# Rework of the adaLN modulation dot products: batched finishing of modulation columns and a new spread of the work over the two halves and the output projection

A Trainium2 kernel in Tile, reviewed for correctness before it was run.

## The reference

~~~python
import jax, jax.numpy as jnp
from jax import lax
import numpy as np
D_MODEL = 1024
BATCH = 1
SEQ = 1024
DEPTH = 1
CHUNK = 128
GM_GROUPS = 8
GM_WIDTH = 512
GM_GROUP_DIM = GM_WIDTH // GM_GROUPS
N_HEADS = 8
N_KV_HEADS = 2
HEAD_DIM = 64
Q_PER_KV = N_HEADS // N_KV_HEADS
Q_WIDTH = N_HEADS * HEAD_DIM
KV_WIDTH = N_KV_HEADS * HEAD_DIM
WINDOW = 128
BLOCK = 128
N_BRANCH = 2
D_FF = ((-(-8 * D_MODEL // 3) + 255) // 256) * 256
IN_WIDTH = 2 * GM_WIDTH + Q_WIDTH + 2 * KV_WIDTH + N_BRANCH * D_MODEL
N_MOD = 6
EPS = 1e-6
NEG_INF = -1e30
kernel_name = "hybrid_gmlp_swa_alibi_adaln_encoder"
def rmsnorm(x, gain):
    xf = x.astype(jnp.float32)
    y = xf * lax.rsqrt(jnp.mean(xf * xf, axis=-1, keepdims=True) + EPS)
    return (y * gain.astype(jnp.float32)).astype(x.dtype)
def alibi_slopes():
    h = jnp.arange(1, N_HEADS + 1, dtype=jnp.float32)
    return jnp.exp2(-8.0 * h / N_HEADS)
def gmlp_branch(u, v, v_gain, w_s, b_s):
    b, s, _ = u.shape
    u = jax.nn.gelu(u)
    v = rmsnorm(jax.nn.gelu(v), v_gain)
    v = v.reshape(b, s // CHUNK, CHUNK, GM_GROUPS, GM_GROUP_DIM)
    mixed = jnp.einsum('gts,bnsgc->bntgc', w_s, v) + b_s.T[None, None, :, :, None]
    return u * mixed.reshape(b, s, GM_WIDTH)
def window_attention_branch(q, k, v, q_gain, k_gain, sink):
    b, s, _ = q.shape
    nb = s // BLOCK
    q = rmsnorm(q.reshape(b, s, N_HEADS, HEAD_DIM), q_gain)
    k = rmsnorm(k.reshape(b, s, N_KV_HEADS, HEAD_DIM), k_gain)
    v = v.reshape(b, s, N_KV_HEADS, HEAD_DIM)
    qb = q.reshape(b, nb, BLOCK, N_KV_HEADS, Q_PER_KV, HEAD_DIM)
    def band(t):
        tp = jnp.pad(t, ((0, 0), (BLOCK, BLOCK), (0, 0), (0, 0)))
        tp = tp.reshape(b, nb + 2, BLOCK, N_KV_HEADS, HEAD_DIM)
        return jnp.concatenate([tp[:, :-2], tp[:, 1:-1], tp[:, 2:]], axis=2)
    kb, vb = band(k), band(v)
    logits = jnp.einsum('bnqkgd,bnskd->bnkgqs', qb, kb).astype(jnp.float32) * (HEAD_DIM ** -0.5)
    qi = jnp.arange(BLOCK)[:, None]
    kj = jnp.arange(3 * BLOCK)[None, :]
    dist = jnp.abs(kj - BLOCK - qi)
    kpos = jnp.arange(nb)[:, None] * BLOCK - BLOCK + jnp.arange(3 * BLOCK)[None, :]
    valid = (dist <= WINDOW)[None] & ((kpos >= 0) & (kpos < s))[:, None, :]
    slopes = alibi_slopes().reshape(N_KV_HEADS, Q_PER_KV)
    bias = -slopes[:, :, None, None] * dist.astype(jnp.float32)[None, None]
    logits = jnp.where(valid[None, :, None, None], logits + bias[None, None], NEG_INF)
    sink_logit = jnp.broadcast_to(
        sink.astype(jnp.float32).reshape(1, 1, N_KV_HEADS, Q_PER_KV, 1, 1),
        logits.shape[:-1] + (1,))
    probs = jax.nn.softmax(jnp.concatenate([logits, sink_logit], axis=-1), axis=-1)[..., :-1]
    out = jnp.einsum('bnkgqs,bnskd->bnqkgd', probs.astype(vb.dtype), vb)
    return out.reshape(b, s, Q_WIDTH)
def hybrid_layer(x, c, w_ada, b_ada, norm1_g, w_in, gm_v_g, gm_w_s, gm_b_s,
                 q_norm_g, k_norm_g, attn_sink, w_a, w_b, w_o, norm2_g,
                 w_ffn_in, w_ffn_out):
    mod = jax.nn.silu(c) @ w_ada + b_ada
    sh1, sc1, gt1, sh2, sc2, gt2 = jnp.split(mod[:, None, :], N_MOD, axis=-1)
    h = rmsnorm(x, norm1_g) * (1.0 + sc1) + sh1
    z = h @ w_in
    cuts = np.cumsum([GM_WIDTH, GM_WIDTH, Q_WIDTH, KV_WIDTH, KV_WIDTH, D_MODEL]).tolist()
    u, v, q, k, va, gate_a, gate_b = jnp.split(z, cuts, axis=-1)
    a_out = gmlp_branch(u, v, gm_v_g, gm_w_s, gm_b_s) @ w_a
    b_out = window_attention_branch(q, k, va, q_norm_g, k_norm_g, attn_sink) @ w_b
    merged = jax.nn.sigmoid(gate_a) * a_out + jax.nn.sigmoid(gate_b) * b_out
    x = x + gt1 * (merged @ w_o)
    h2 = rmsnorm(x, norm2_g) * (1.0 + sc2) + sh2
    f_gate, f_up = jnp.split(h2 @ w_ffn_in, 2, axis=-1)
    x = x + gt2 * ((jax.nn.silu(f_gate) * f_up) @ w_ffn_out)
    return x
def setup_inputs(seed: int = 0) -> dict:
    key = jax.random.key(seed)
    ks = jax.random.split(key, 20)
    f32 = jnp.float32
    def nrm(k, shape, scale):
        return jax.random.normal(k, shape, f32) * scale
    def gain(k, shape):
        return 1.0 + 0.02 * jax.random.normal(k, shape, f32)
    L, D = DEPTH, D_MODEL
    return {
        "x": nrm(ks[0], (BATCH, SEQ, D), 1.0),
        "c": nrm(ks[1], (BATCH, D), 1.0),
        "w_ada": nrm(ks[2], (L, D, N_MOD * D), 0.5 * D ** -0.5),
        "b_ada": nrm(ks[3], (L, N_MOD * D), 0.02),
        "norm1_g": gain(ks[4], (L, D)),
        "w_in": nrm(ks[5], (L, D, IN_WIDTH), D ** -0.5),
        "gm_v_g": gain(ks[6], (L, GM_WIDTH)),
        "gm_w_s": nrm(ks[7], (L, GM_GROUPS, CHUNK, CHUNK), CHUNK ** -0.5),
        "gm_b_s": gain(ks[8], (L, GM_GROUPS, CHUNK)),
        "q_norm_g": gain(ks[9], (L, HEAD_DIM)),
        "k_norm_g": gain(ks[10], (L, HEAD_DIM)),
        "attn_sink": nrm(ks[11], (L, N_HEADS), 0.5),
        "w_a": nrm(ks[12], (L, GM_WIDTH, D), GM_WIDTH ** -0.5),
        "w_b": nrm(ks[13], (L, Q_WIDTH, D), Q_WIDTH ** -0.5),
        "w_o": nrm(ks[14], (L, D, D), D ** -0.5),
        "norm2_g": gain(ks[15], (L, D)),
        "w_ffn_in": nrm(ks[16], (L, D, 2 * D_FF), D ** -0.5),
        "w_ffn_out": nrm(ks[17], (L, D_FF, D), D_FF ** -0.5),
    }
def reference(x, c, w_ada, b_ada, norm1_g, w_in, gm_v_g, gm_w_s, gm_b_s,
              q_norm_g, k_norm_g, attn_sink, w_a, w_b, w_o, norm2_g,
              w_ffn_in, w_ffn_out):
    for l in range(DEPTH):
        x = hybrid_layer(x, c, w_ada[l], b_ada[l], norm1_g[l], w_in[l], gm_v_g[l],
                         gm_w_s[l], gm_b_s[l], q_norm_g[l], k_norm_g[l], attn_sink[l],
                         w_a[l], w_b[l], w_o[l], norm2_g[l], w_ffn_in[l], w_ffn_out[l])
    return x
_drawn_inputs = setup_inputs
def setup_inputs(seed=0):
    import zlib
    import numpy as np
    out = dict(_drawn_inputs(seed))
    spreads = {}
    factors = {'b_ada': 2.792,
     'norm1_g': 8.0,
     'gm_v_g': 8.0,
     'gm_b_s': 8.0,
     'q_norm_g': 8.0,
     'k_norm_g': 8.0,
     'attn_sink': 8.0,
     'norm2_g': 8.0}
    for name, (base, spread) in spreads.items():
        noise = np.random.default_rng([zlib.crc32(name.encode()), seed]).standard_normal(out[name].shape)
        drawn = base * np.exp(spread * noise) if base else spread * noise
        out[name] = __import__('jax').numpy.asarray(drawn.astype(out[name].dtype))
    for name, factor in factors.items():
        out[name] = (out[name] * factor).astype(out[name].dtype)
    return out
~~~

## The kernel before

This version passed the check below.

Parts that the change does not touch are left out, as marked.

~~~python
from contextlib import ExitStack
import concourse.bass as bass
import concourse.tile as tile
from concourse import mybir
from concourse.masks import make_identity
from concourse._compat import with_exitstack
F32 = mybir.dt.float32
F32R = mybir.dt.float32r
BF16 = mybir.dt.bfloat16
AF = mybir.ActivationFunctionType
ALU = mybir.AluOpType
AX = mybir.AxisListType
PSUM = bass.MemoryType.PSUM
P = 128
D = 1024
S = 1024
KT = D // P
HALF = 512
NT = HALF // P
NB = S // P
GW = 512
GROUPS = 8
HD = 64
NH = 8
NKV = 2
QPK = NH // NKV
DFF = 2816
NF = DFF // P
EPS = 1e-6
NEG = -1e30
UNIT = 1024
FA, FB, FC = 2, 1, 4
PLAIN_GATES = 2
# ... lines 34 to 56 left out
):
# ... lines 58 to 70 left out
    V, A, G, T = (Engine(e) for e in (nc.vector, nc.scalar, nc.gpsimd, nc.tensor))
    pool = lambda name, bufs=1, **kw: tc.tile_pool(name=name, bufs=bufs, **kw)
# ... lines 73 to 78 left out
    dram = ctx.enter_context(tc.tile_pool(name="dram", bufs=1, space=bass.MemoryType.DRAM))
# ... lines 80 to 84 left out
    def mm_bank():
        return psum.tile([P, 512], F32, tag="mm", name=nm("mm"))
    def at_bank():
        return psum.tile([P, 512], F32, tag="at", name=nm("at"))
    def tmp(dt=F32):
        return t2.tile([P, 512], dt, tag="t2", name=nm("t2"))
    def stream(tag):
        return t2.tile([P, 512], F32, tag=tag, name=nm(tag), bufs=2)
    def midt(dt, shape):
        return mid.tile([P, 2048], dt, tag="mid", name=nm("mid")).rearrange(
            "p (a b) -> p a b", a=shape
        )
    def hid():
        return hpool.tile([P, 2048], F32R, tag="h", name=nm("h")).rearrange(
            "p (a b) -> p a b", a=4
        )
    def sm(n, name):
        return small.tile([P, n], F32, tag=name, name=nm(name))
    def load(dst, src):
        tc.keep_in_program_order(nc.sync.dma_start(dst, src))
    def store(dst, src):
        nc.gpsimd.dma_start(dst, src)
    def after(ins, prev):
        if prev is not None:
            tc.add_manual_dep(
# ... lines 110 to 113 left out
    def raw_unit(src):
        r = wpool.tile([P, UNIT], F32, tag="raw", name=nm("raw"))
        load(r, src)
        return r
    def unit(src, eng=None, raw=None):
        r = raw if raw is not None else raw_unit(src)
        h = wpool.tile([P, UNIT], F32R, tag="wh", name=nm("wh"))
        l = wpool.tile([P, UNIT], F32R, tag="wl", name=nm("wl"))
# ... lines 122 to 128 left out
    ident = const.tile([P, P], F32, tag="ident", name="ident")
    make_identity(nc, ident)
    identr = const.tile([P, P], F32R, tag="identr", name="identr")
    V.tensor_copy(identr, ident)
    ones = const.tile([P, P], F32, tag="ones", name="ones")
    V.memset(ones, 1.0)
    zeros = const.tile([P, P], F32R, tag="zeros", name="zeros")
    V.tensor_scalar(zeros, ones, 0.0, None, op0=ALU.mult)
    nhalf = const.tile([P, 16], F32, tag="nhalf", name="nhalf")
    V.memset(nhalf, -0.5)
    epsc = const.tile([P, 1], F32, tag="epsc", name="epsc")
    V.memset(epsc, EPS)
    cc = const.tile([P, 72], F32, tag="cc", name="cc")
    bada, g1c, g2c, bsT = cc[:, :48], cc[:, 48:56], cc[:, 56:64], cc[:, 64:72]
    base = const.tile([P, 48], F32, tag="base", name="base")
    def load_cond():
        crow = wpool.tile([P, UNIT], F32, tag="raw", name="crow")[0:1, :]
        load(crow, c.unsqueeze(0))
        load(cc, cols)
        return crow
    def silu_rows(crow):
# ... lines 150 to 152 left out
        return pcs
    def silu_cond(pcs):
        for i, pc in enumerate(pcs):
            A.activation(silu_c[:, i * 512 : (i + 1) * 512], pc, AF.Silu)
    mod = const.tile([P, 48], F32, tag="mod", name="mod")
    acc_mod = const.tile([P, 48], F32, tag="acc_mod", name="acc_mod")
    SH1, SC1, GT1, SH2, SC2, GT2 = (8 * i for i in range(6))
    def ada_base():
        for sc, g in ((SC1, g1c), (SC2, g2c)):
            V.scalar_tensor_tensor(out=base[:, sc : sc + 8], in0=bada[:, sc : sc + 8], scalar=1.0,
                                   in1=g, op0=ALU.add, op1=ALU.mult)
        V.tensor_scalar(base[:, GT1:SH2], bada[:, GT1:SH2], 0.5, None, op0=ALU.mult)
    def ada_dot(r, col, cast=None, row=None):
        c1 = slice(col, col + 1)
        V.scalar_tensor_tensor(
            out=r, in0=r, scalar=1.0, in1=silu_c if row is None else row, op0=ALU.mult, op1=ALU.mult,
            accum_out=acc_mod[:, c1],
        )
        if cast is not None:
            A.copy(*cast)
        factor, added = 1.0, bada
        if GT1 <= col < SH2:
            factor, added = 0.5, base
        for sc, g in ((SC1, g1c), (SC2, g2c)):
            if sc <= col < sc + 8:
                factor, added = g[:, col - sc : col - sc + 1], base
        A.activation(mod[:, c1], acc_mod[:, c1], AF.Identity, bias=added[:, c1], scale=factor)
    def ada_pair(k):
        r = midt(F32, 2)
        if k > 1:
            load(r.rearrange("p a b -> p (a b)"), w_ada1[k])
        else:
            for i in range(2):
                load(r[:, i, :], w_ada1[k, :, i * D : (i + 1) * D])
        return r
    x1d = dram.tile([D, S], F32, tag="x1d", name="x1d")
    hd = dram.tile([2, D, HALF], F32, tag="hd", name="hd")
    cd = dram.tile([P, D], F32, tag="cd", name="cd")
    pd = dram.tile([2, KT, 2, P, HALF], F32, tag="pd", name="pd")
    md = dram.tile([2, PLAIN_GATES * P, HALF], F32, tag="md", name="md")
    NP = NF // 2
    wS = dram.tile([NP, P, 4 * HALF], F32, tag="wS", name="wS")
    tA = dram.tile([NP, P, 4 * HALF], F32, tag="tA", name="tA")
    tB = dram.tile([NP, P, 4 * HALF], F32, tag="tB", name="tB")
# ... lines 197 to 199 left out
    silu_c = apool.tile([P, D], F32, tag="silu_c", name="silu_c")
    rows = apool.tile([P, GW + 2 * HD + NH], F32, tag="rows", name="rows")
    vgain, gq, gk = rows[:, :GW], rows[:, GW : GW + HD], rows[:, GW + HD : GW + 2 * HD]
    sinkb = rows[:, GW + 2 * HD :]
    gqk = apool.tile([P, HD], F32, tag="gqk", name="gqk")
    nsink = apool.tile([P, NH], F32, tag="nsink", name="nsink")
    bias = apool.tile([P, NH, 384], BF16, tag="bias", name="bias")
    def attention_constants():
        load(rows, rowv.partition_broadcast(P))
        tc.keep_in_program_order(V.scalar_tensor_tensor(
            out=gqk, in0=gq, scalar=HD ** -0.5, in1=gk, op0=ALU.mult, op1=ALU.mult))
        V.tensor_scalar(nsink, sinkb, -1.0, None, op0=ALU.mult)
    def bias_base():
        d0, d1 = tmp()[:, :384], tmp()[:, :384]
        G.iota(d0, pattern=[[1, 384]], base=-P, channel_multiplier=-1,
               allow_small_or_imprecise_dtypes=True)
        V.tensor_scalar(d1, d0, -1.0, None, op0=ALU.mult)
# ... lines 217 to 225 left out
    kbuf = apool.tile([P, 2, NKV, 5 * P], F32R, tag="kbuf", name="kbuf")
# ... lines 227 to 246 left out
    def ss_tile():
        return small.tile([P, 640], F32, tag="ss", name=nm("ss"), bufs=1)
    rcol = [const.tile([P, 5], F32, tag=f"rcol{i}", name=f"rcol{i}") for i in range(4)]
# ... lines 250 to 256 left out
    def modulate(src, rb, k, sc, sh, hH, hL, dst):
        shift = mod[:, sh + k : sh + k + 1]
        V.scalar_tensor_tensor(out=dst, in0=src, scalar=mod[:, sc + k : sc + k + 1], in1=rb,
                               op0=ALU.mult, op1=ALU.mult)
# ... lines 261 to 282 left out
    def v_tile(ps):
        vt = attp.tile([P, 2, P], F32R, tag="vt", name=nm("vt"), bufs=5)
# ... lines 285 to 318 left out
    def q_split(q):
        q3 = q.rearrange("p (h d) -> p h d", d=HD)
        out = []
        for g in range(2):
            qg = q3[:, g * 4 : g * 4 + 4, :]
            qhl = attp.tile([P, 512], F32R, tag="pt", name=nm("qhl"), bufs=6)
# ... lines 325 to 340 left out
    def scores(b, koff, kv, qs):
        lo, nsb, c0 = window(b, koff)
        n = nsb * P
        kc = slice(lo * P, lo * P + n)
        nmx = sm(QPK, "nmx")
        lbs = []
        for j in range(QPK):
# ... lines 348 to 351 left out
            lb = attp.tile([P, 384], F32, tag="lb", name=nm("lb"), bufs=8)[:, :n]
            V.tensor_tensor_reduce(
                out=lb, in0=ps[:, :n], in1=bias[:, h, c0 : c0 + n], op0=ALU.add,
                op1=ALU.min, scale=-1.0, scalar=nsink[:, h : h + 1], accum_out=nmx[:, j : j + 1],
            )
            lbs.append(lb)
        return lbs, nmx, sm(QPK, "es")
    def exps(lbs, nmx, es, kv):
        V.tensor_tensor(es, sinkb[:, kv * QPK : (kv + 1) * QPK], nmx, op=ALU.add)
        den = sm(QPK, "den")
        for j in range(QPK):
            act[0] = after(A.activation(lbs[j], lbs[j], AF.Exp, bias=nmx[:, j : j + 1], scale=-1.0,
                                        accum_out=den[:, j : j + 1]), act[0])
        act[0] = after(A.activation(es, es, AF.Exp), act[0])
        return den
# ... lines 367 to 371 left out
    def transposed(lbs):
        pts = []
        for c in range(0, lbs[0].shape[-1], P):
# ... lines 375 to 377 left out
            pH = attp.tile([P, 512], F32R, tag="pt", name=nm("pH"), bufs=6)
            pL = attp.tile([P, 512], F32R, tag="pt", name=nm("pL"), bufs=6)
# ... lines 380 to 382 left out
    def values(b, koff, kv, pts, vts, i, oH, oL):
        lo = window(b, koff)[0]
        po = at_bank()
        for sb, pt in enumerate(pts):
            vt = vts[lo + sb]
            for e in range(2):
                T.matmul(po, vt[:, kv, :], pt[e], start=sb + e == 0,
                         stop=sb == len(pts) - 1 and e == 1)
        rows = slice(kv * HD, (kv + 1) * HD)
        rest = slice((1 - kv) * HD, (2 - kv) * HD)
        o = stream("xs")[rows, :]
        A.copy(o, po[rest, :])
        V.tensor_tensor(o, po[rows, :], o, op=ALU.add)
        cols = slice(i * P, (i + 1) * P)
        split(o.rearrange("p (j t) -> p j t", t=P), oH[rows, :, cols], oL[rows, :, cols], G)
    EARLY = 6
# ... lines 399 to 401 left out
    def open_ffn():
# ... lines 403 to 405 left out
        for part in range(2):
            t = fp.tile([P, 2048], F32R, tag=f"b22{'hl'[part]}", name=nm("first"))
            firsts[part] = t
    def first_unit(i):
        r = raw_unit(w_gate[EARLY - 2 + i])
        h, l = (firsts[p][:, i * UNIT : (i + 1) * UNIT] for p in range(2))
        A.copy(h, r)
        V.tensor_tensor(l, r, h.bitcast(F32), op=ALU.subtract)
        return h, l
    halo_v = {}
    x1B = []
    h2 = [None, None]
    h2m = []
    h_next = []
    early = []
    sums = []
    ada_queue = [b + i for b in (GT1, SC2, SH2) for i in range(8)]
    def ada_next(n):
        for _ in range(n):
            if ada_queue:
                col = ada_queue.pop(0)
                ada_dot(raw_unit(w_ada2[col - GT1]), col)
    ada_loaded = []
    def ada_load():
        r = midt(F32, 2)
        for i in range(2):
            if ada_queue:
                col = ada_queue.pop(0)
                load(r[:, i, :], w_ada2[col - GT1])
                ada_loaded.append((r[:, i, :], col))
    def x_rows(hf, k):
        return xT[k * P : (k + 1) * P, hf * HALF : (hf + 1) * HALF]
    def half(hf):
        base = hf * NT
        koff = 0 if hf == 0 else NT - 1
        if hf == 0:
            in_order[0] = True
            xt = [midt(F32, 1) for _ in range(3)]
            xt = [xt[k // 3][:, 0, k % 3 * 640 : (k % 3 + 1) * 640] for k in range(KT)]
            hl4 = midt(F32R, 16)
            base_bias = bias_base()
            A.activation(sm(QPK, "es"), ones[:, :QPK], AF.Silu)
# ... lines 448 to 451 left out
            for k in range(KT):
                load(xt[k], xT[k * P : (k + 1) * P, :640])
            r = ada_pair(0)
            wq0, wk0 = raw_unit(w_q[0]), raw_unit(w_kv[0])
            cond = silu_rows(crow)
            total = at_bank()
            open_bank(total, identr, zeros)
            keep_going(total, identr, zeros, 18)
            ss = ss_tile()
            sqs = [midt(F32, 1)[:, 0, :] for _ in range(3)]
            for k in range(KT):
                sq = sqs[k // 3][:, k % 3 * 640 : (k % 3 + 1) * 640]
# ... lines 464 to 467 left out
                if k == 1:
                    silu_cond(cond)
            for i in range(NT + 1):
                T.matmul(total[:, i : i + 1], ss[:, i * P : (i + 1) * P], ones[:, 0:1], start=False,
# ... lines 472 to 474 left out
            wq, wk = ([wpool.tile([P, UNIT], F32R, tag=x, name=nm(x)) for x in ("wh", "wl")]
                      for _ in range(2))
            ada_dot(r[:, 0, :], SC1, (wq[0], wq0))
            V.reciprocal(rcol[0], root)
            ada_dot(r[:, 1, :], SH1)
            kbk = [at_bank() for _ in range(2)]
            open_bank(kbk[0], identr, zeros)
# ... lines 482 to 496 left out
        for k in range(KT):
            if hf == 0:
                x = xt[k]
                h4 = hl4[:, k, :]
                sh = mod[:, SH1 + k : SH1 + k + 1]
                if k < KT - 1:
                    r = ada_pair(k + 1)
                for cs in ((slice(0, HALF), slice(HALF, 640)) if k == 0 else (slice(0, 640),)):
                    V.scalar_tensor_tensor(
                        out=x[:, cs], in0=x[:, cs], scalar=mod[:, SC1 + k : SC1 + k + 1],
                        in1=rp[cs.start > 0] if k == 0 else rb, op0=ALU.mult, op1=ALU.mult)
                A.activation(hH[k // 4][:, k % 4, :], x[:, :HALF], AF.Identity, bias=sh)
# ... lines 509 to 527 left out
                if src is not None:
                    raw = raw_unit(src)
                    w_next = [wpool.tile([P, UNIT], F32R, tag=x, name=nm(x)) for x in ("wh", "wl")]
                cast = (w_next[0], raw) if src is not None else None
                if 0 < k < KT - 1:
                    ada_dot(r[:, 0, :], SC1 + k + 1, cast)
                V.scalar_tensor_tensor(out=hL[k // 4][:, k % 4, :], in0=x[:, :HALF], scalar=sh,
                                       in1=hH[k // 4][:, k % 4, :].bitcast(F32),
                                       op0=ALU.add, op1=ALU.subtract)
                if k == 0:
                    ada_dot(r[:, 0, :], SC1 + k + 1)
                if k < KT - 1:
                    ada_dot(r[:, 1, :], SH1 + k + 1)
                if src is not None:
                    lows.append((w_next, raw))
                    if k == 4:
                        wk = w_next
                    else:
                        wq_next = w_next
            elif k == 0:
                wq, wk = early.pop(0), early.pop(0)
            if hf == 1:
                if k in (0, 2, 4):
                    wq_raw = raw_unit(w_q[k // 2 + 1])
                if k == 2:
                    wk_raw = raw_unit(w_kv[1])
                if k == 4:
                    wk = unit(None, V, wk_raw)
                if k in (1, 3, 5):
                    wq_next = unit(None, V, wq_raw)
                for _ in range((0, 2, 3, 1, 2, 3, 3, 0)[k]):
                    ada_dot(*ada_loaded.pop(0))
                for _ in range((2, 1, 1, 1, 1, 1, 0, 0)[k]):
                    ada_load()
            sts = [(hH[k // 4][:, k % 4, t * P : (t + 1) * P], hL[k // 4][:, k % 4, t * P : (t + 1) * P])
                   for t in range(NT)]
            ksts = sts + [(hl4[:, k, :], hl4[:, KT + k, :])] if hf == 0 else sts[1:]
            oq, ok = (k % 2) * 512, (k % 4) * 256
            q_parts = [(qps[t], sts[t], wq, oq, 512, True, True) for t in range(NT)]
            k_parts = [(kps[t], ksts[t], wk, ok, 256, hf == 1 or t == 4, hf == 1 or t % 2 or t == 4)
                   for t in range(nkv)]
            for group in ((q_parts, k_parts) if hf == 1 and k == 4 else (q_parts + k_parts,)):
                if hf == 0:
                    if k == 4:
                        passes, late = [(e, q_parts) for e in range(3)], [(e, k_parts) for e in range(3)]
# ... lines 573 to 578 left out
                for e, part in passes:
                    for ps, st, w, o, n, first, last in part:
                        for e1 in ((0, 1) if e is None else (e,)):
                            T.matmul(ps, st[e1 // 2], w[e1 % 2][:, o : o + n],
                                     start=k + e1 == 0 and first,
# ... lines 584 to 587 left out
        if hf == 0:
# ... lines 589 to 591 left out
            attention_constants()
            store(cd, silu_c)
        vts = {}
        if hf == 1:
            G.tensor_copy(kbuf[:, :, :, 0 : 2 * P], kbuf[:, :, :, 3 * P : 5 * P].bitcast(F32))
            vts[0], vts[1] = halo_v[3], halo_v[4]
        qs = [midt(F32R, 16), midt(F32R, 16)]
        wvs = [unit(w_v[0], V)]
        in_order[0] = True
        qraw = midt(F32, 4)
        for t in range(NT):
            (V.tensor_copy if t % 2 else A.copy)(qraw[:, t, :], qps[t])
        kraw, banks = [], []
        for b in range(3):
            w = 512 if hf == 0 and b < 2 else 256
            r = attp.tile([P, 512], F32, tag="pt", name=nm("kraw"), bufs=6)
# ... lines 608 to 610 left out
        def v_product(k):
            wv = wvs[k // 2]
            o = (k % 2) * 512
            for t in range(NT):
                cols = slice(t * P, (t + 1) * P)
                mm3(vps[t], (hH[k // 4][:, k % 4, cols], hL[k // 4][:, k % 4, cols]),
                     (wv[0][:, o : o + 512], wv[1][:, o : o + 512]), k == 0, k == KT - 1)
# ... lines 618 to 623 left out
        def prepare(eng=G):
            if srcs:
                units.append(unit(srcs.pop(0), eng))
        def begin_unit():
            r = raw_unit(srcs.pop(0))
            h, l = (wpool.tile([P, UNIT], F32R, tag=x, name=nm(x)) for x in ("wh", "wl"))
            A.copy(h, r)
# ... lines 631 to 636 left out
        def gate_part(wg, pg, ks):
            for k in ks:
                kc = slice(k * P, (k + 1) * P)
                mm3(pg, (wg[0][:, kc], wg[1][:, kc]),
                    (hH[k // 4][:, k % 4, :], hL[k // 4][:, k % 4, :]), k == 0, k == KT - 1)
# ... lines 642 to 645 left out
        def u_filler(k, ts):
            wu = units[k // 2]
            if not ups:
                ups.extend(mm_bank() for _ in range(NT))
            o = (k % 2) * 512
# ... lines 651 to 684 left out
        kdt = mid.tile([P, 2048], F32, tag="mid", name=nm("kd")).rearrange(
# ... lines 686 to 733 left out
        for s in range(nw):
# ... lines 735 to 744 left out
            if s == nw - 1:
                for vg in vgs:
                    act[0] = after(A.activation(vg, vg, AF.Gelu_apprx_tanh), act[0])
                for t, vg in enumerate(vgs[:3]):
                    V.tensor_tensor_reduce(
                        out=stream("hs"), in0=vg, in1=vg, op0=ALU.mult, op1=ALU.add,
                        scale=1.0, scalar=0.0, accum_out=vr[:, t : t + 1])
            if s:
                i, kv = work[s - 1]
                values(base + i, koff, kv, pts, vts, i, oH, oL)
            if s == nw - 1:
                A.activation(stream("hs"), vgs[3], AF.Square, accum_out=vr[:, 3:])
                for vg in vgs[:2]:
                    V.tensor_tensor(vg, vg, vgain, op=ALU.mult)
# ... lines 759 to 766 left out
        for t, vg in enumerate(vgs):
            cs = slice(t * HD, (t + 1) * HD)
            v3 = vg.rearrange("p (g d) -> p g d", d=HD)
            A.activation(vH[:, :, cs], v3, AF.Identity, scale=vr[:, t : t + 1])
# ... lines 771 to 776 left out
        i, kv = work[-1]
        values(base + i, koff, kv, pts, vts, i, oH, oL)
        fill(99)
        prepare()
        ws = units[8]
        for gp in range(GROUPS // 2):
            pg = at_bank()
            for e in range(2):
                g = 2 * gp + e
                wc = slice(g * P, (g + 1) * P)
                mm3(pg[:, e * 256 : (e + 1) * 256], (ws[0][:, wc], ws[1][:, wc]),
                    (vH[:, g, :], vL[:, g, :]), True, True)
# ... lines 789 to 795 left out
        def gate_act(pg):
            sg = tmp()
            A.activation(sg, pg, AF.Tanh, scale=0.5)
            return sg
        sgs = [gate_act(pg) for pg in gates0]
        prepare()
        for ct in range(4):
            pt = at_bank()
            for t in range(NT):
                T.transpose(pt[:, t * P : (t + 1) * P], ut[:, t, ct * P : (ct + 1) * P], ident)
            split(pt, gH[:, ct, :], gL[:, ct, :])
        if hf == 1:
            assert not ada_queue
            open_ffn()
            tokens_begin()
        wabs = units[9:11]
        in_order[0] = True
        for d in range(KT):
            if hf == 1 or d < 2:
                in_order[0] = True
            if d + 2 < KT and hf == 0:
                wabs.append(unit(w_ab[d + 2]))
            elif d + 2 < KT:
                raw = raw_unit(w_ab[d + 2])
                wabs.append(wtiles())
                A.copy(wabs[-1][0], raw)
# ... lines 822 to 831 left out
            if hf == 1 and d < 2:
                for t, h, q in tokens_raw[2 * d : 2 * d + 2]:
                    load(t, hd[h, q * HALF : (q + 1) * HALF, :].rearrange("(a p) t -> p a t", p=P))
            wab = wabs[d]
            ms = []
            for j, (o, br) in enumerate(((512, (oH, oL)), (0, (gH, gL)))):
                pb = mm_bank()
                for k in range(4):
                    kc = slice(o + k * P, o + (k + 1) * P)
                    mm3(pb, (wab[0][:, kc], wab[1][:, kc]),
                        (br[0][:, k, :], br[1][:, k, :]), k == 0, k == 3)
# ... lines 843 to 846 left out
                if d < PLAIN_GATES:
                    sg = sgs.pop(0)
                    V.scalar_tensor_tensor(out=sg, in0=sg, scalar=1.0, in1=pb, op0=ALU.add, op1=ALU.mult)
                    ms.append(sg)
# ... lines 851 to 865 left out
            if d < 4:
                if d == 0:
                    ssn = ss_tile()[:, :HALF]
                    xs = [midt(F32, 4), midt(F32, 4)]
                    for q in range(2):
                        load(xs[q], xT[q * HALF : (q + 1) * HALF, HALF:].rearrange("(a p) t -> p a t", p=P))
                for k in (2 * d, 2 * d + 1):
                    in_order[0] = k == 0
                    sumsq(xs[k // 4][:, k % 4, :], k == 0, ssn)
                    in_order[0] = False
            if d == 4:
                h_next.extend([[hid(), hid()], [hid(), hid()]])
            if d > 1:
                ada_next(4 if d < 4 else 2 if d == 4 else 0)
            if d > 4:
                for k in ((0, 1), (2, 3, 4), (5, 6, 7))[d - 5]:
                    xk = xs[k // 4][:, k % 4, :]
                    hi, lo = (t[k // 4][:, k % 4, :] for t in h_next)
                    modulate(xk, rb, k, SC1, SH1, hi, lo, xk)
                    store(hd[1, k * P : (k + 1) * P, :], xk)
        in_order[0] = False
        return hH, hL
    Q = HALF
    def fpt(name):
        return fps[0].tile([P, 2048], F32R, tag=name, name=nm(name)).rearrange("p (a b) -> p a b", a=4)
    def split_low(src, h, l):
# ... lines 892 to 899 left out
    def wtiles(n=UNIT):
        h = wpool.tile([P, UNIT], F32R, tag="wh", name=nm("wh"))
        l = wpool.tile([P, UNIT], F32R, tag="wl", name=nm("wl"))
# ... lines 903 to 905 left out
    def tokens_begin():
        x0, x1, m0, m1 = (midt(F32, 4) for _ in range(4))
        tokens_raw.extend(((m0, 1, 0), (x0, 0, 0), (x1, 0, 1), (m1, 1, 1)))
        shift = lambda k: mod[:, SH1 + k : SH1 + k + 1]
        (t1h, t1l), (t2h, t2l), (b22h, b22l) = ((fpt(f"{n}h"), fpt(f"{n}l")) for n in ("tt1", "tt2", "b22"))
        gblk.update(T1=(t1h, t1l), T2=(t2h, t2l), B22=(b22h, b22l))
# ... lines 912 to 926 left out
        def t34_split(name, m, k):
            if k == 0:
                gblk[name] = (midt(F32R, 4), midt(F32R, 4))
            A.copy(gblk[name][0][:, k, :], m[:, k, :])
        def b22_low(k):
# ... lines 932 to 950 left out
    def run_tokens(n):
        for _ in range(n):
            if tokens:
                tokens.pop(0)()
    GD = range(PLAIN_GATES, KT)
    ga_raw, gb_raw, gunits = {}, {}, {}
    gsum = []
    def load_ga(d):
        if d < KT:
            ga_raw[d] = raw_unit(w_ga[d])
    def load_gb(d):
        if d < KT:
            gb_raw[d] = raw_unit(w_gb[d])
    def gate_sums(d, u):
        if d < KT:
            if not gsum:
                gsum.append(fps[0].tile([P, UNIT], F32, tag="ru", name="gsum"))
# ... lines 968 to 987 left out
    STEPS = ((0, 0, "B11", "a", True), (0, 1, "B21", "b", True), (1, 0, "T2", "a", False),
# ... lines 989 to 998 left out
    def gate_products(hH, hL):
# ... lines 1000 to 1016 left out
        for d in GD:
            banks = {}
            for i, (u, part, t, b, first) in enumerate(STEPS):
# ... lines 1020 to 1067 left out
                if (d, i) == (GD[0], 5):
                    for hf in range(2):
                        merged.append([midt(F32, 4), midt(F32, 4)])
                        pool_dma(merged[hf][0][:, :PLAIN_GATES, :],
                                 md[hf].rearrange("(a p) t -> p a t", p=P))
# ... lines 1073 to 1088 left out
        in_order[0] = False
        return (mH, mL), merged[1]
    wo_units = []
    def out_projection(hf, m, m_next):
        mH, mL = m
        if hf == 1:
            h2[0] = [[hid(), hid()], [hid(), hid()]]
            dst = h2[0]
            x1B.extend([midt(F32, 4), midt(F32, 4)])
            h2m.extend([midt(F32, 4), midt(F32, 4)])
        else:
            out = [[midt(F32R, 4), midt(F32R, 4)] for _ in range(2)]
        ss = ss_tile()[:, :HALF]
        def second_norm(k):
            xk = stream("hs")
            load(xk, x1d[k * P : (k + 1) * P, :HALF])
            hi, lo = (t[k // 4][:, k % 4, :] for t in dst)
            modulate(xk, rb, k, SC2, SH2, hi, lo, h2m[k // 4][:, k % 4, :])
        for d in range(KT):
            wo = wo_units.pop(0)
            if d + 2 < KT:
                wo_units.append(unit(w_o[d + 2]))
            elif hf == 0:
                wo_units.append(unit(w_o[d + 2 - KT]))
            elif d == KT - 1:
                raw1 = raw_unit(w_gate[1])
                raw2.append(raw_unit(w_gate[2]))
            if hf == 1 and d == 6:
                early.append(unit(w_gate[0], V))
# ... lines 1118 to 1120 left out
            xr = stream("xs")
            load(xr, x_rows(hf, d))
            pw = mm_bank()
            for k in range(KT):
                kc = slice(k * P, (k + 1) * P)
                mm3(pw, (wo[0][:, kc], wo[1][:, kc]),
                    (mH[k // 4][:, k % 4, :], mL[k // 4][:, k % 4, :]), k == 0, k == KT - 1)
            if hf == 1:
                if d == 0:
                    col_rstd(sums[0], NT, rcol[2])
                elif d == 1:
                    rb = spread(rcol[2], NT)
                for k in ((), (0,), (1, 2), (3,), (4, 5), (6,), (7,), ())[d]:
                    second_norm(k)
            else:
                split(m_next[d // 4][:, d % 4, :], out[0][d // 4][:, d % 4, :],
                      out[1][d // 4][:, d % 4, :])
            x1 = tmp() if hf == 0 else x1B[d // 4][:, d % 4, :]
            V.scalar_tensor_tensor(out=x1, in0=pw, scalar=mod[:, GT1 + d : GT1 + d + 1], in1=xr,
                                   op0=ALU.mult, op1=ALU.add)
            sumsq(x1, d == 0, ss)
            store(x1d[d * P : (d + 1) * P, hf * HALF : (hf + 1) * HALF], x1)
            if hf == 1 and d == KT - 1:
                early.append(unit(None, V, raw1))
        in_order[0] = False
        sums.append(ss)
        if hf == 0:
            return out
# ... lines 1149 to 1155 left out
    RG, RU, U = {}, {}, {}
    def gate_raw(f):
        r = wpool.tile([P, UNIT], F32, tag="raw", name=nm("raw"))
# ... lines 1159 to 1188 left out
    BLK = {"B11": B11, "B21": B21, "T1": T1, "T2": T2}
# ... lines 1190 to 1196 left out
    def plain_row(f):
        o = banks[f, "x"] = at_bank()
        w = U[f, 3]
        for part, t in enumerate((B11, B21)):
            for k in range(4):
                ks = slice(part * Q + k * P, part * Q + (k + 1) * P)
                for j, (p, q) in enumerate(((0, 0), (0, 1), (1, 0))):
                    T.matmul(o, w[p][:, ks], t[q][:, k, :], start=part + k + j == 0,
                             stop=part == 1 and k == 3 and j == 2)
    def hidden_tiles(f):
        e, t = divmod(f, 2)
        if e not in hidden:
            hidden[e] = [mid.tile([P, 2048], F32, tag="mid", name=nm("hid"))]
# ... lines 1210 to 1247 left out
    def hidden_sums(f):
        e, t = divmod(f, 2)
        if t == 0:
            hidden[e].append(mid.tile([P, 2048], F32, tag="mid", name=nm("hid")))
# ... lines 1252 to 1265 left out
    def load_out(e):
        wo_raw[e] = mid.tile([P, 2048], F32, tag="mid", name=nm("wo"))
# ... lines 1268 to 1277 left out
    SHA = lambda k: mod[:, SH2 + k : SH2 + k + 1]
    chain = []
    def scaled(x, k, col, rb):
        V.scalar_tensor_tensor(out=x[:, k, :], in0=x[:, k, :], scalar=mod[:, SC2 + col : SC2 + col + 1],
                               in1=rb, op0=ALU.mult, op1=ALU.mult)
# ... lines 1283 to 1335 left out
    PLAIN = ((0, 3),)
# ... lines 1337 to 1351 left out
    OUT = (
# ... lines 1353 to 1363 left out
    def fetch(n):
        if n < len(work):
            i, e = work[n]
            if outp:
                r = outp[0].tile([P, UNIT], F32, tag="raw2", name=nm("raw2"))
            else:
                r = wpool.tile([P, UNIT], F32, tag="raw", name=nm("raw"))
# ... lines 1371 to 1373 left out
    def split_step(n):
        if n < len(work):
            if n % 5 < 3:
                ready[n] = wtiles()
            else:
                ready[n] = [outp[0].tile([P, UNIT], F32R, tag=f"o{x}", name=nm(f"o{x}"), bufs=2)
                            for x in "hl"]
            split2(raws[n], *ready[n])
    with tc.manual_schedule():
        U[4, 0], U[5, 0], U[0, 0], U[1, 0] = early
        buf = mid.tile([P, 2048], F32, tag="mid", name=nm("ws"))
        ws, ups = buf[:, :UNIT], (buf[:, UNIT:], fp.tile([P, UNIT], F32, tag="ru", name="ru"))
# ... lines 1386 to 1466 left out
        acc = [[None, None], [None, None]]
        c1, e7, e4 = (midt(F32, 4) for _ in range(3))
        def load_acc(q, hf):
            acc[q][hf] = midt(F32, 4)
            pool_dma(acc[q][hf], x1d[q * HALF : (q + 1) * HALF, hf * HALF : (hf + 1) * HALF]
                .rearrange("(a p) t -> p a t", p=P))
        def put(q, hf, d, cs=slice(0, Q)):
            (dma if (q, hf) == (0, 1) else pool_dma)(
                outT[(4 * q + d) * P : (4 * q + d + 1) * P, hf * HALF + cs.start : hf * HALF + cs.stop],
                acc[q][hf][:, d, cs])
        def finish(i, d, bank, cs=slice(0, Q)):
            gt = mod[:, GT2 + d : GT2 + d + 1]
            if i == 0:
                A.copy(c1[:, d, :], bank)
# ... lines 1481 to 1498 left out
        def finish_rest(i, d):
            if i == 3:
                o = acc[0][1][:, d, :]
                V.scalar_tensor_tensor(out=o, in0=c1[:, d, :], scalar=mod[:, GT2 + d : GT2 + d + 1],
                                       in1=o, op0=ALU.mult, op1=ALU.add)
            elif i == 5:
# ... lines 1505 to 1512 left out
        ngt = sm(4, "ngt")
        cond = midt(F32, 2)[:, 0, :]
        gt2 = []
        def step_mm(n, d, cs=slice(0, Q)):
            i, e = work[n]
            _, _, b, first = OUT[i]
            w = ready[n]
            ds, ts = slice(d * P, (d + 1) * P), slice(Q + cs.start, Q + cs.stop)
            for j, (p, q) in enumerate(((0, 0), (0, 1), (1, 0))):
                T.matmul(sets[b][d][:, cs], w[p][:, ds], w[q][:, ts], start=first and e + j == 0,
                         stop=e == NP - 1 and j == 2, skip_group_check=True)
        sets = {}
        for n, (i, e) in enumerate(work):
# ... lines 1526 to 1532 left out
            elif last:
                halves = (slice(0, 256), slice(256, 512))
                for d in range(4):
                    for cs in halves if d == 3 else (slice(0, Q),):
                        for m in (n - 1, n):
                            step_mm(m, d, cs)
            if e < NP - 1:
                split_step(n + 4)
            fetch(n + 12)
            if n == 6:
                dma(cond, cd)
            if 8 <= n < 24 and n % 2 == 0:
                r = wpool.tile([P, UNIT], F32, tag="raw", name=nm("raw"))
                dma(r, w_ada2[GT2 - GT1 + n // 2 - 4])
                gt2.append(r)
            if n > 11 and n % 2 == 0 and gt2:
                ada_dot(gt2.pop(0), GT2 + n // 2 - 6, row=cond)
                if n == 26:
                    V.tensor_scalar(ngt, mod[:, GT2 + 4 : GT2 + 8], -1.0, None, op0=ALU.mult)
            if n in (8, 24, 40, 52):
                m = (8, 24, 40, 52).index(n)
                load_acc(m // 2, m % 2)
            if e == NP - 1:
                for d in range(3 if last else 4):
                    finish(i, d, sets[b][d])
                split_step(n + 4)
            if last:
                for cs in halves:
                    finish(i, 3, sets[b][3], cs)
# ... lines 1562 to 1565 left out
def _layout(inputs):
# ... lines 1567 to 1570 left out
    def tm(w, kk):
        k, n = w.shape
        return w.reshape(k // 128 // kk, kk, 128, n).transpose(0, 2, 1, 3).reshape(-1, 128, kk * n)
    def col(v):
        return v.reshape(-1, 128).T
    a = {k: np.asarray(v) for k, v in inputs.items()}
# ... lines 1577 to 1582 left out
    out = {
        "xT": xt,
        "c": a["c"][0],
        "cols": np.concatenate([col(a["b_ada"][0]), col(a["norm1_g"][0]), col(a["norm2_g"][0]),
                                a["gm_b_s"][0].T], axis=1),
        "rowv": np.concatenate([a["gm_v_g"][0], a["q_norm_g"][0], a["k_norm_g"][0],
                                a["attn_sink"][0]]),
        "w_ada1": ada[[1, 0]].transpose(1, 2, 0, 3).reshape(8, 128, 2048),
        "w_ada2": ada[2:].reshape(32, 128, 1024),
        "w_u": tm(w_in[:, 0:512], 2),
        "w_v": tm(w_in[:, 512:1024], 2),
# ... lines 1594 to 1605 left out
def kernel(**inputs):
# ... lines 1607 to 1613 left out
    for name, a in _layout(inputs).items():
        arrays[f"in_{name}_dram"] = a
        args.append(nc.dram_tensor(f"in_{name}_dram", a.shape, _mybir.dt.from_np(a.dtype), kind="ExternalInput").ap())
    args.append(nc.dram_tensor("out_0_dram", (1024, 1024), _mybir.dt.float32, kind="ExternalOutput").ap())
# ... lines 1618 to 1623 left out
~~~

## The change

The change takes the per-column ScalarE finishing step out of the later modulation columns. Each column's dot product only fills `acc_mod`, and one or two VectorE operations finish a whole block of eight columns in `mod`. The 24 queued columns are spread more evenly: four in the first half, twelve in the second half's projection loop, and the last eight in the first output projection, which reloads the silu row from `cd`. The final GT2 block in the FFN output phase uses the same helper.

~~~diff
--- before.py
+++ after.py
@@ -161,12 +161,12 @@
         for sc, g in ((SC1, g1c), (SC2, g2c)):
             V.scalar_tensor_tensor(out=base[:, sc : sc + 8], in0=bada[:, sc : sc + 8], scalar=1.0,
                                    in1=g, op0=ALU.add, op1=ALU.mult)
         V.tensor_scalar(base[:, GT1:SH2], bada[:, GT1:SH2], 0.5, None, op0=ALU.mult)
-    def ada_dot(r, col, cast=None, row=None):
+    def ada_dot(r, col, cast=None):
         c1 = slice(col, col + 1)
         V.scalar_tensor_tensor(
-            out=r, in0=r, scalar=1.0, in1=silu_c if row is None else row, op0=ALU.mult, op1=ALU.mult,
+            out=r, in0=r, scalar=1.0, in1=silu_c, op0=ALU.mult, op1=ALU.mult,
             accum_out=acc_mod[:, c1],
         )
         if cast is not None:
             A.copy(*cast)
@@ -419,21 +419,32 @@
     h_next = []
     early = []
     sums = []
     ada_queue = [b + i for b in (GT1, SC2, SH2) for i in range(8)]
-    def ada_next(n):
+    ada_loaded = []
+    def ada_late(r, col, row):
+        V.scalar_tensor_tensor(out=r, in0=r, scalar=1.0, in1=row, op0=ALU.mult, op1=ALU.mult,
+                               accum_out=acc_mod[:, col : col + 1])
+        if col % 8 == 7:
+            b = slice(col - 7, col + 1)
+            if col - 7 == GT1:
+                V.scalar_tensor_tensor(out=mod[:, b], in0=acc_mod[:, b], scalar=0.5, in1=base[:, b],
+                                       op0=ALU.mult, op1=ALU.add)
+            elif col - 7 == SC2:
+                V.tensor_tensor(mod[:, b], acc_mod[:, b], g2c, op=ALU.mult)
+                V.tensor_tensor(mod[:, b], mod[:, b], base[:, b], op=ALU.add)
+            else:
+                V.tensor_tensor(mod[:, b], acc_mod[:, b], bada[:, b], op=ALU.add)
+    def ada_next(n, row=None):
         for _ in range(n):
-            if ada_queue:
-                col = ada_queue.pop(0)
-                ada_dot(raw_unit(w_ada2[col - GT1]), col)
-    ada_loaded = []
+            col = ada_queue.pop(0)
+            ada_late(raw_unit(w_ada2[col - GT1]), col, silu_c if row is None else row)
     def ada_load():
         r = midt(F32, 2)
         for i in range(2):
-            if ada_queue:
-                col = ada_queue.pop(0)
-                load(r[:, i, :], w_ada2[col - GT1])
-                ada_loaded.append((r[:, i, :], col))
+            col = ada_queue.pop(0)
+            load(r[:, i, :], w_ada2[col - GT1])
+            ada_loaded.append((r[:, i, :], col))
     def x_rows(hf, k):
         return xT[k * P : (k + 1) * P, hf * HALF : (hf + 1) * HALF]
     def half(hf):
         base = hf * NT
@@ -554,11 +565,11 @@
                 if k == 4:
                     wk = unit(None, V, wk_raw)
                 if k in (1, 3, 5):
                     wq_next = unit(None, V, wq_raw)
-                for _ in range((0, 2, 3, 1, 2, 3, 3, 0)[k]):
-                    ada_dot(*ada_loaded.pop(0))
-                for _ in range((2, 1, 1, 1, 1, 1, 0, 0)[k]):
+                for _ in range((0, 0, 2, 2, 2, 3, 3, 0)[k]):
+                    ada_late(*ada_loaded.pop(0), silu_c)
+                if k < 6:
                     ada_load()
             sts = [(hH[k // 4][:, k % 4, t * P : (t + 1) * P], hL[k // 4][:, k % 4, t * P : (t + 1) * P])
                    for t in range(NT)]
             ksts = sts + [(hl4[:, k, :], hl4[:, KT + k, :])] if hf == 0 else sts[1:]
@@ -804,9 +815,8 @@
             for t in range(NT):
                 T.transpose(pt[:, t * P : (t + 1) * P], ut[:, t, ct * P : (ct + 1) * P], ident)
             split(pt, gH[:, ct, :], gL[:, ct, :])
         if hf == 1:
-            assert not ada_queue
             open_ffn()
             tokens_begin()
         wabs = units[9:11]
         in_order[0] = True
@@ -874,10 +884,10 @@
                     sumsq(xs[k // 4][:, k % 4, :], k == 0, ssn)
                     in_order[0] = False
             if d == 4:
                 h_next.extend([[hid(), hid()], [hid(), hid()]])
-            if d > 1:
-                ada_next(4 if d < 4 else 2 if d == 4 else 0)
+            if d in (2, 3):
+                ada_next(2)
             if d > 4:
                 for k in ((0, 1), (2, 3, 4), (5, 6, 7))[d - 5]:
                     xk = xs[k // 4][:, k % 4, :]
                     hi, lo = (t[k // 4][:, k % 4, :] for t in h_next)
@@ -1097,8 +1107,10 @@
             x1B.extend([midt(F32, 4), midt(F32, 4)])
             h2m.extend([midt(F32, 4), midt(F32, 4)])
         else:
             out = [[midt(F32R, 4), midt(F32R, 4)] for _ in range(2)]
+            cond = midt(F32, 2)[:, 0, :]
+            load(cond, cd)
         ss = ss_tile()[:, :HALF]
         def second_norm(k):
             xk = stream("hs")
             load(xk, x1d[k * P : (k + 1) * P, :HALF])
@@ -1132,8 +1144,9 @@
                     rb = spread(rcol[2], NT)
                 for k in ((), (0,), (1, 2), (3,), (4, 5), (6,), (7,), ())[d]:
                     second_norm(k)
             else:
+                ada_next((0, 0, 2, 2, 2, 2, 0, 0)[d], cond)
                 split(m_next[d // 4][:, d % 4, :], out[0][d // 4][:, d % 4, :],
                       out[1][d // 4][:, d % 4, :])
             x1 = tmp() if hf == 0 else x1B[d // 4][:, d % 4, :]
             V.scalar_tensor_tensor(out=x1, in0=pw, scalar=mod[:, GT1 + d : GT1 + d + 1], in1=xr,
@@ -1545,9 +1558,9 @@
                 r = wpool.tile([P, UNIT], F32, tag="raw", name=nm("raw"))
                 dma(r, w_ada2[GT2 - GT1 + n // 2 - 4])
                 gt2.append(r)
             if n > 11 and n % 2 == 0 and gt2:
-                ada_dot(gt2.pop(0), GT2 + n // 2 - 6, row=cond)
+                ada_late(gt2.pop(0), GT2 + n // 2 - 6, cond)
                 if n == 26:
                     V.tensor_scalar(ngt, mod[:, GT2 + 4 : GT2 + 8], -1.0, None, op0=ALU.mult)
             if n in (8, 24, 40, 52):
                 m = (8, 24, 40, 52).index(n)
~~~

## The check

The check is the build for the chip, then a run in the instruction-level simulator with its race detector on. The run must end, and the outputs must be finite and agree with the reference within bounds. The ways it can end:

A. it passes
B. a data race: two accesses to the same memory (SBUF, PSUM or DRAM) that nothing orders, a PSUM bank conflict among them
C. a semaphore race: a wait that different increments can meet, or an increment or clear that is not ordered with a wait and can change what the wait sees
D. deadlock or hang: instructions wait on each other for ever, whether the build finds the cycle, the simulator stops, or the run times out
E. NaN or inf turns up in an output or on the way
F. wrong values: finite, but they differ from the reference by more than the check allows
G. a read of memory that was never written or still holds another tile's data, or an access out of bounds
H. the build refuses the kernel: no space, an operand or instruction that the hardware rules do not allow, or a check of the builder such as low-precision accumulation
I. the chip stops the program with an error

## The review, before the run

**Queue counts.** `ada_queue` holds 24 columns.
- Half 0 takes 2+2 at `d in (2, 3)`.
- Half 1 takes six `ada_load()` calls of two, which is 12.
- `out_projection(0)` takes (0,0,2,2,2,2,0,0), which is 8. The total is 24, so the unguarded `pop(0)` is safe if that block of the `d` loop runs only for half 0. It refills `h_next` and writes `hd[1]`, so it must.
- `ada_loaded` drains 0,0,2,2,2,3,3,0 against two loads per trip for `k < 6`. Its length after each trip is 2,4,4,4,4,3,0, so it never underflows.

**Block formulas.** Each matches the old per-column form.
- GT1: `0.5*acc + base`, with `base = 0.5*bada`.
- SC2: `acc*g2c + base`, with `base = (bada+1)*g2c`.
- SH2 and GT2: `acc + bada`.

**When each block is complete.**
- GT1 finishes with column 23 in half 1. Its first reader is `out_projection`. Safe.
- SC2 finishes with column 39 at half 1, `k == 6`. Safe.
- SH2 finishes with column 31 in `out_projection(0)` at `d == 5`. Its first reader is `second_norm` in `out_projection(1)`. Safe.
- GT2 columns 40 to 47 are accumulated at n = 12, 14, ..., 26. `mod[:, 40:48]` is now written only when `col % 8 == 7`, at n = 26. Before the change, column 40+j was finished at n = 12+2j, so columns 40 to 43 were ready by n = 18.

**Readers of GT2.** This is the place that deserves the least trust.
- `finish(i, d, bank)` takes `gt = mod[:, GT2 + d : GT2 + d + 1]` and runs at every `e == NP - 1`. NP is 11, so with `work` ordered by product the ends fall at n = 10, 21, 32, 43, and so on.
- At n = 10 only `A.copy(c1[:, d, :], bank)` runs, and it needs no gate.
- `acc[0][0]` is loaded first, at n = 8, and `acc[0][1]` follows at n = 24. That fits the first output block being finished by product 1 at n = 21, with `gt` as the per-partition scalar.
- If so, `mod[:, 40:44]` is read five steps before its only write. The block sits in `manual_schedule`, so nothing moves the write forward. Dependency tracking sees a read with no earlier writer and only makes the n = 26 write wait for it.
- `mod` is a `const` tile whose GT2 columns nobody else writes, so the simulator holds NaN there. `acc[0][0]` becomes NaN and `put(0, 0, d)` sends it to `outT`.
- `ngt` at n = 26 runs after the block write and is fine.
- The body of `finish` for i = 1 and the `OUT` table are not shown. If the first gated block ends at n = 32 instead, the new order is legal.

**Slots.**
- The new `cond` takes a `mid` slot in `out_projection(0)` until `d == 5`. There `out` needs four slots and `merged[1]` two.
- The peaks elsewhere, such as `out_projection(1)` with 4+2+2, suggest eight slots or more. Seven fit if `mH` and `mL` lie in another pool. If they also lie in `mid`, the extra tile could block the split at `d == 4`; this is a small deadlock risk.
- The extra `raw` tiles are loaded in program order and consumed by VectorE soon after. No consumer depends on a later load.
- In half 1 the `ada_load` tiles never exceed two live plus one being released, as before.

**Ordering.** `load(cond, cd)` reads a tracked DRAM tile that `store(cd, silu_c)` wrote in half 0. `silu_c` is used only in the halves, and `cond` replaces it afterwards. `acc_mod` columns are written through `accum_out` and read by later VectorE operations, which the framework tracks. No manual semaphore or PSUM bank is touched.

**Operand rules.** All new operations are fp32 in SBUF on equal partitions. They use forms already present in the kernel.

A 0.27, B 0.02, C 0.01, D 0.06, E 0.40, F 0.05, G 0.16, H 0.02, I 0.01

Forecast: E

## The result

The version read memory that it had not written, or went out of bounds.

~~~text
RuntimeError: Attempt to read data for sbuf tensor mod_95 (id: 14) accessed memory that's uninitialized
~~~

## The repair

A later version passed the same check. Against the failing version:

~~~diff
--- before.py
+++ after.py
@@ -418,25 +418,25 @@
     h2m = []
     h_next = []
     early = []
     sums = []
     ada_queue = [b + i for b in (GT1, SC2, SH2) for i in range(8)]
     ada_loaded = []
     def ada_late(r, col, row):
         V.scalar_tensor_tensor(out=r, in0=r, scalar=1.0, in1=row, op0=ALU.mult, op1=ALU.mult,
                                accum_out=acc_mod[:, col : col + 1])
-        if col % 8 == 7:
-            b = slice(col - 7, col + 1)
-            if col - 7 == GT1:
+        if col % 4 == 3:
+            b = slice(col - 3, col + 1)
+            if col < SH2:
                 V.scalar_tensor_tensor(out=mod[:, b], in0=acc_mod[:, b], scalar=0.5, in1=base[:, b],
                                        op0=ALU.mult, op1=ALU.add)
-            elif col - 7 == SC2:
-                V.tensor_tensor(mod[:, b], acc_mod[:, b], g2c, op=ALU.mult)
+            elif SC2 <= col < GT2:
+                V.tensor_tensor(mod[:, b], acc_mod[:, b], g2c[:, col - SC2 - 3 : col - SC2 + 1], op=ALU.mult)
                 V.tensor_tensor(mod[:, b], mod[:, b], base[:, b], op=ALU.add)
             else:
                 V.tensor_tensor(mod[:, b], acc_mod[:, b], bada[:, b], op=ALU.add)
     def ada_next(n, row=None):
         for _ in range(n):
             col = ada_queue.pop(0)
             ada_late(raw_unit(w_ada2[col - GT1]), col, silu_c if row is None else row)
     def ada_load():
         r = midt(F32, 2)
~~~

## Why

**The fault.** The GT2 columns of `mod` (40 to 47) are written too late for their first reader.

Before the change, `ada_dot` ended each column with `A.activation(mod[:, c1], acc_mod[:, c1], AF.Identity, ...)`. The FFN output loop now calls `ada_late(gt2.pop(0), GT2 + n // 2 - 6, cond)` instead. Apart from the product left in `r`, that helper writes only `acc_mod[:, col : col + 1]` until `if col % 8 == 7:` holds.

**Counting the trips.** Rows are loaded at even n from 8 to 22, which gives eight. The dot products run at n = 12, 14, ..., 26, so column 40 + j comes at n = 12 + 2j.
- Old form: columns 40, 41, 42 and 43 of `mod` are ready at n = 12, 14, 16 and 18.
- New form: none is ready until column 47, at n = 26.

**The reader.** `finish(i, d, bank)` takes `gt = mod[:, GT2 + d : GT2 + d + 1]` and runs where `e == NP - 1`, with NP = 11. If `work` runs through each product's e in turn, the product ends are n = 10, 21, 32 and so on. At n = 10, i is 0 and the printed part of that branch does `A.copy(c1[:, d, :], bank)`, which needs no gate. At n = 21, i is 1, and `acc[0][0]` has been loaded since n = 8.

By n = 21 the dot products of columns 40 to 44 are in `acc_mod`, but nothing has carried them into `mod`. A read of columns 40 to 43 there meets bytes that no instruction has written. The tool reports this as uninitialized memory in `mod_95`. Other columns of `mod` were written long before, so the tile exists and only part of it is empty.

The loop stands under `tc.manual_schedule()`. Dependency tracking does not help either, since a read that precedes the only write in program order has no earlier writer to wait for.

**The repair.** `if col % 4 == 3:` with `b = slice(col - 3, col + 1)` finishes four columns at a time. Columns 40 to 43 are written at n = 18, before n = 21. Columns 44 to 47 are written at n = 26, before `ngt` reads them in the same trip. This is a cure: the real values arrive before the reader, through the same formula as before.

The other edited lines follow from the smaller block. `col < SH2` and `SC2 <= col < GT2` replace the tests `col - 7 == GT1` and `col - 7 == SC2`, which would fail for the lower four columns of each group of eight. `g2c[:, col - SC2 - 3 : col - SC2 + 1]` cuts the gain to four columns. They are needed for right values and shapes, but they do not themselves remove the early read.

The finer blocks for GT1, SC2 and SH2 play no part in the cure as far as the printed readers show. In the failing version these blocks are complete by half 1 at `k == 3`, half 1 at `k == 6`, and `out_projection(0)` at `d == 5`. Their printed readers all come later. The new spread of `ada_queue` and the reload of `cond` are untouched by the repair.

**Not settled.** The message names the tensor, not the column or the instruction. The body of `finish` for i = 1 and the order of `work` are in lines left out. That the failing read is the one at n = 21 is inferred. It rests on the repair, which changes only when the lower four columns of each block are written. Among the printed readers, only those of GT2 can fall between the two times.

## On a chip

Yes, by the code, if the read is the one inferred above: it would take whatever bytes SBUF held in `mod[:, 40:44]`, and the first gated output block would be scaled by them, giving wrong or non-finite results unless those bytes happened to hold the right values. Nothing in the code would raise an error there. No chip run is shown.

## The review in hindsight

The review named the cause and chose another letter. It counted the only write of `mod[:, 40:48]` to n = 26, placed the first gated finish at n = 21, and called the GT2 readers the least trusted place. That count is the step that found the fault.

The slip came after it: "so the simulator holds NaN there. `acc[0][0]` becomes NaN and `put(0, 0, d)` sends it to `outT`." This assumed the read would be let through and the NaN would travel to the output. The simulator stopped at the read itself. The review's own sentence, "`mod[:, 40:44]` is read five steps before its only write", already describes a read of memory that was never written. That event comes before any NaN can reach a result, so G should have stood above E.

Its caveat that the i = 1 body of `finish` and `OUT` were not visible was fair. Its counts for `ada_queue`, `ada_loaded` and the other three blocks agree with the code. The repair leaves the two queues alone and only finishes the lower four columns of those blocks earlier.

## What to carry to other kernels

When per-element finishing is batched into one operation per block, the whole block becomes ready only at its last element. For each block, compare that trip with the first trip that reads any element of it, and do so for every caller of the shared helper. A block that fits three callers can still be too coarse for a fourth whose readers run between its producers. A read placed before the only write is not saved by dependency tracking, and here the simulator stopped at that read, before any NaN was reported in a result.
